# A change to a kernel

A Trainium2 kernel in raw Bass. Each change is traced through the code before it is run; then its result is given, and at the end why.

## The inputs

From the reference program:

~~~python
D_MODEL = 1024
BATCH = 1
SEQ = 512
DEPTH = 2
HEAD_DIM = 64
NSA_HEADS = 8
NSA_KV_GROUPS = 2
NSA_HPG = NSA_HEADS // NSA_KV_GROUPS
CMP_LEN = 32
CMP_STRIDE = 16
CMP_HIDDEN = 256
SEL_BLOCK = 64
SEL_TOPK = 16
WINDOW = 512
NSA_QBLOCK = 64
FORCE_BONUS = 1e4
GLA_HEADS = 4
GLA_DK = 32
GLA_DV = 64
GLA_RANK = 16
GLA_TAU = 16.0
GLA_CHUNK = 64
SG_GROUPS = 4
SG_CH = 64
SG_CHUNK = 128
NSA_W = NSA_HEADS * HEAD_DIM
GLA_W = GLA_HEADS * GLA_DV
SG_W = SG_GROUPS * SG_CH
D_MIX = NSA_W + GLA_W + SG_W
KV_W = NSA_KV_GROUPS * HEAD_DIM
IN_SIZES = (NSA_W, KV_W, KV_W, KV_W, KV_W, KV_W, KV_W, NSA_HEADS * 3,
            GLA_HEADS * GLA_DK, GLA_HEADS * GLA_DK, GLA_W, GLA_RANK, GLA_W, 2 * SG_W)
D_IN = sum(IN_SIZES)
D_FF = -(-8 * D_MODEL // (3 * 256)) * 256
ROPE_THETA = 10000.0
NORM_EPS = 1e-6
DEPTH_2 = 1
GRID_W = 64
CTX_LEN = 256
Q_BLOCK = 128
DIFF_HEADS = 4
DIFF_V_DIM = 2 * HEAD_DIM
DIFF_WIDTH = DIFF_HEADS * DIFF_V_DIM
GQA_Q_HEADS = 8
GQA_KV_HEADS = 2
def setup_inputs(seed=0):
    out = dict(first_inputs(seed))
    for name, value in second_inputs(seed + 1).items():
        if name != "x":
            out[name + "_2"] = value
    return out
def setup_inputs(seed=0):
    import zlib
    import numpy as np
    out = dict(_drawn_inputs(seed))
    spreads = {}
    factors = {'attn_norm': 4.719,
     'cmp_pos_k': 8.0,
     'cmp_pos_v': 3.573,
     'gla_b_up': 5.949,
     'gla_norm': 8.0,
     'sg_ln_g': 8.0,
     'sg_ln_b': 8.0,
     'ffn_norm': 4.953,
     'final_norm': 2.759,
     'b_mod_2': 6.382,
     'norm1_g_2': 8.0,
     'norm2_g_2': 8.0,
     'diff_lq1_2': 8.0,
     'diff_lk1_2': 8.0,
     'diff_lq2_2': 5.757,
     'diff_lk2_2': 3.771,
     'diff_subln_g_2': 8.0,
     'gqa_q_norm_g_2': 8.0,
     'gqa_k_norm_g_2': 8.0,
     'peer_wq_2': 3.835,
     'peer_subkeys_2': 3.808,
     'peer_u_2': 4.279,
     'peer_v_2': 3.805,
     'final_norm_g_2': 2.838}
    for name, (base, spread) in spreads.items():
        noise = np.random.default_rng([zlib.crc32(name.encode()), seed]).standard_normal(out[name].shape)
        drawn = base * np.exp(spread * noise) if base else spread * noise
        out[name] = __import__('jax').numpy.asarray(drawn.astype(out[name].dtype))
    for name, factor in factors.items():
        out[name] = (out[name] * factor).astype(out[name].dtype)
    return out
~~~

## The kernel

This version passes the check below. Parts that the changes do not touch are left out, as marked.

~~~python
import itertools
from contextlib import ExitStack
import numpy as np
import concourse.bass as bass
from concourse import mybir
F32 = mybir.dt.float32
F32R = mybir.dt.float32r
BF16 = mybir.dt.bfloat16
U32 = mybir.dt.uint32
ALU = mybir.AluOpType
ACT = mybir.ActivationFunctionType
AX_X = mybir.AxisListType.X
P = 128
D = 1024
KT = D // P
S = 512
ST = S // P
CTX = 256
HD = 64
DEPTH = 2
# ... lines 21 to 33 left out
TOPK = 16
PH = 8
NKEY = 128
PICKS = PH * TOPK
GT = 2
NAMES = itertools.count()
def sbuf(nc, shape, dt):
    return nc.sbuf_tensor(f"sbuf{next(NAMES)}", shape, dt)
def psum(nc, shape, dt):
    return nc.psum_tensor(f"psum{next(NAMES)}", shape, dt)
class Sems:
    def __init__(self, nc, ctx):
        self.nc, self.ctx = nc, ctx
    def one(self, name, credit=0):
        handle = self.ctx.enter_context(self.nc.semaphore(f"{name}_{next(NAMES)}"))
        self.ctx.callback(self.nc.gpsimd.sem_clear, handle)
        if credit:
            self.nc.gpsimd.sem_inc(handle, credit)
        return handle
    def two(self, name, credit=0):
        return [self.one(name + "0", credit), self.one(name + "1", credit)]
def wait_apart(eng, sem, value, passed):
    eng.wait_ge(sem, value)
    eng.sem_inc(passed, 1)
# ... lines 58 to 64 left out
def split_products(nc, acc, kt, w_high, w_low, x_high, x_low):
    for k in range(kt):
        nc.tensor.matmul(acc, w_high(k), x_high(k), start=(k == 0), stop=False)
        nc.tensor.matmul(acc, w_high(k), x_low(k), start=False, stop=False)
        mm = nc.tensor.matmul(acc, w_low(k), x_high(k), start=False, stop=(k == kt - 1))
    return mm
# ... lines 71 to 79 left out
def load_all(nc, moves):
    with ExitStack() as ctx:
        landed = Sems(nc, ctx).one("copies_landed")
        block = ctx.enter_context(nc.Block())
        @block.sync
        def _(sp):
            for dst, src in moves:
                sp.dma_start(dst, src).then_inc(landed, 16)
            sp.wait_ge(landed, 16 * len(moves))
def rmsnorm(nc, C, src, gain, dst, n=S, shift=None, gain_src=None, high=None, low=None, then_load=None,
            src_landed=None):
    with ExitStack() as ctx:
        sem = Sems(nc, ctx)
        squares = ctx.enter_context(sbuf(nc, [P, KT, S], F32))
        root = ctx.enter_context(sbuf(nc, [P, S], F32))
        inv = ctx.enter_context(sbuf(nc, [P, S], F32))
# ... lines 96 to 98 left out
        block = ctx.enter_context(nc.Block())
        @block.sync
        def _(sp):
            if gain_src is not None:
                sp.dma_start(gain, gain_src).then_inc(gain_landed, 16)
            if then_load is not None:
                then_load(sp)
# ... lines 106 to 119 left out
        def _(pe):
            for k in range(KT):
                pe.wait_ge(squared, k + 1)
                mm = nc.tensor.matmul(total[:, :n], C.ones[:, :], squares[:, k, :n], start=(k == 0), stop=(k == KT - 1))
            mm.then_inc(summed, 1)
        @block.vector
        def _(dve):
            def lower(k):
                dve.wait_ge(highs, k + 1)
                nc.vector.tensor_tensor(low[:, k, :n], dst[:, k, :n], high[:, k, :n].bitcast(F32), ALU.subtract)
# ... lines 130 to 146 left out
def project_add_split(nc, C, weight, kt, x_high, x_low, x, gate=None):
    with ExitStack() as ctx:
        sem = Sems(nc, ctx)
        w = ctx.enter_context(sbuf(nc, [P, kt * P], F32))
        w_high, w_low = [ctx.enter_context(sbuf(nc, [P, 2, kt * P], F32R)) for _ in range(2)]
        acc = ctx.enter_context(psum(nc, [P, 2, S], F32))
        w_landed, high_done, low_done = sem.one("w_landed"), sem.one("high_done"), sem.one("low_done", 1)
        mm_done, added = sem.two("mm_done", 1), sem.two("added", 1)
        block = ctx.enter_context(nc.Block())
        @block.sync
        def _(sp):
            def body(p, s):
                sp.wait_ge(low_done, 2 * p + s + 1)
                sp.dma_start(w[:, :], weight[2 * p + s]).then_inc(w_landed, 16)
            paired(sp, KT, body)
# ... lines 162 to 171 left out
        def _(act):
            def body(p, s):
                act.wait_ge(w_landed, 16 * (2 * p + s) + 16)
                act.wait_ge(mm_done[s], p + 1)
                nc.scalar.activation(w_high[:, s, :], w[:, :], ACT.Copy).then_inc(high_done, 1)
            paired(act, KT, body)
        @block.vector
        def _(dve):
            def split(p, s):
                dve.wait_ge(high_done, 2 * p + s + 1)
                nc.vector.tensor_tensor(w_low[:, s, :], w[:, :], w_high[:, s, :].bitcast(F32),
                                        ALU.subtract).then_inc(low_done, 1)
# ... lines 184 to 192 left out
        sem = Sems(nc, ctx)
        w = ctx.enter_context(sbuf(nc, [P, 2, KT * P], F32))
        w_high, w_low = [ctx.enter_context(sbuf(nc, [P, 2, KT * P], F32R)) for _ in range(2)]
        sig = ctx.enter_context(sbuf(nc, [P, 2, S], F32))
        prod = ctx.enter_context(sbuf(nc, [P, 2, S], F32))
        acc = ctx.enter_context(psum(nc, [P, 4, S], F32))
        w_landed, high_done, gated = sem.two("w_landed"), sem.two("high_done"), sem.two("gated")
        rounded = sem.one("rounded")
        low_done, mm_done = sem.two("low_done", 1), sem.two("mm_done", 1)
        product, kept = sem.two("product", 1), sem.two("kept", 1)
        block = ctx.enter_context(nc.Block())
# ... lines 204 to 212 left out
        def _(sp):
            def body(p, s):
                for j in range(2):
                    sp.wait_ge(low_done[j], 2 * p + s + 1)
                    sp.dma_start(w[:, j, :], weight[j, 2 * p + s]).then_inc(w_landed[j], 16)
            paired(sp, FT, body)
# ... lines 219 to 230 left out
            def split(i, j):
                act.wait_ge(w_landed[j], 16 * i + 16)
                act.wait_ge(mm_done[j], i + 1)
                nc.scalar.activation(w_high[:, j, :], w[:, j, :], ACT.Copy).then_inc(high_done[j], 1)
# ... lines 235 to 243 left out
            def split(i, j):
                dve.wait_ge(high_done[j], i + 1)
                nc.vector.tensor_tensor(w_low[:, j, :], w[:, j, :], w_high[:, j, :].bitcast(F32),
                                        ALU.subtract).then_inc(low_done[j], 1)
# ... lines 248 to 262 left out
    def __init__(self, q, k, v, kind, keys, first_q=False, first_k=False, first_v=False):
        self.q, self.k, self.v, self.kind, self.keys = q, k, v, kind, keys
# ... lines 265 to 279 left out
class Rows:
    def __init__(self, tiles, high, low, n):
        self.tiles, self.high, self.low, self.n = tiles, high, low, n
        self.results, self.used = len(tiles), len(tiles) * KT * P
    def loads(self, w):
        return [(w[:, m * KT * P:(m + 1) * KT * P], tile[0]) for m, tile in enumerate(self.tiles)]
    def finish(self, m):
        return self.tiles[m][1]
class Cols:
    def __init__(self, weight, width, dst, high, low, n):
        self.weight, self.width, self.dst, self.high, self.low, self.n = weight, width, dst, high, low, n
        self.each = min(S // width, n // P)
        self.results, self.used = n // P // self.each, KT * width
# ... lines 293 to 297 left out
    Z = 4
    def __init__(self, nc, ctx, C, units, tables=(None, None, None), tables_landed=None, tables_need=0):
        self.nc, self.C, self.units = nc, C, units
# ... lines 301 to 303 left out
        self.w_landed = Sems(nc, ctx).two("w_landed")
# ... lines 305 to 308 left out
    def load(self, sp, u):
        for dst, src in self.units[u].loads(self.w[:, u % 2, :]):
            sp.dma_start(dst, src).then_inc(self.w_landed[u % 2], 16)
    def run(self, load_next=None):
        nc, C, units, w, Z = self.nc, self.C, self.units, self.w, self.Z
# ... lines 314 to 319 left out
        first = lambda r: results[r][1] == 0
# ... lines 321 to 331 left out
             roped) = [sem.one(x) for x in ("high_done", "low_done", "mm_done", "evacuated", "squared", "summed", "rooted",
                                            "inverted", "normed", "turn_done", "cos_done", "sin_done", "roped")]
# ... lines 334 to 423 left out
                def split(u):
                    used = units[u].used
                    act.wait_ge(self.w_landed[u % 2], self.need[u])
                    if u >= 2:
                        act.wait_ge(mm_done, res0[u - 1])
                    nc.scalar.activation(w_high[:, u % 2, 0:used], w[:, u % 2, 0:used], ACT.Copy).then_inc(high_done, 1)
# ... lines 430 to 456 left out
                def lower(u):
                    used = units[u].used
                    dve.wait_ge(high_done, u + 1)
                    nc.vector.tensor_tensor(w_low[:, u % 2, 0:used], w[:, u % 2, 0:used], w_high[:, u % 2, 0:used].bitcast(F32),
                                            ALU.subtract).then_inc(low_done, 1)
# ... lines 462 to 496 left out
    for _ in range(WARM):
        nc.tensor.matmul(bank[:, :], C.ident_r[:, :], C.ident_r[:, :].unsqueeze(1).to_broadcast([P, S // P, P]),
                         start=True, stop=True)
def attention(nc, C, items, q_src, k_src, v_src, n_q, n_k, n_v, keypad, dv, out, gates=None, own_mask=None, lam=None,
# ... lines 501 to 503 left out
    HALVES = 2 if wide else 1
    NT = ST // HALVES
# ... lines 506 to 517 left out
        sem = Sems(nc, ctx)
        sb = lambda shape, dt=F32: ctx.enter_context(sbuf(nc, shape, dt))
# ... lines 520 to 527 left out
        part = sb([P, 2, NT, dv])
# ... lines 529 to 532 left out
        shifted = ctx.enter_context(psum(nc, [P, 2, S], F32))
# ... lines 534 to 546 left out
        block = ctx.enter_context(nc.Block())
# ... lines 548 to 917 left out
        sem = Sems(nc, ctx)
        ps = ctx.enter_context(psum(nc, [P, 4, S], F32))
        turned, highs, lows = sem.one("turned"), sem.one("highs_made"), sem.one("lows_made")
        block = ctx.enter_context(nc.Block())
        @block.tensor
        def _(pe):
            for c in range(count):
                if c >= 4:
                    pe.wait_ge(lows, c - 3)
                for t in range(ST):
                    mm = nc.tensor.transpose(ps[:, c % 4, t * P:(t + 1) * P], src[:, t, c * P:(c + 1) * P], C.ident[:, :])
                mm.then_inc(turned, 1)
        @block.scalar
        def _(act):
            for c in range(count):
                act.wait_ge(turned, c + 1)
                nc.scalar.activation(high[:, c, :], ps[:, c % 4, :], ACT.Copy).then_inc(highs, 1)
        @block.vector
        def _(dve):
            for c in range(count):
                dve.wait_ge(highs, c + 1)
                nc.vector.tensor_tensor(low[:, c, :], ps[:, c % 4, :], high[:, c, :].bitcast(F32), ALU.subtract).then_inc(lows, 1)
def cast_masks(nc, src_q, src_k, cmp_q, cmp_k):
    with ExitStack() as ctx:
        sem = Sems(nc, ctx)
        q, k = ctx.enter_context(sbuf(nc, [P, ST, 32], F32)), ctx.enter_context(sbuf(nc, [32, S], F32))
        landed, cast = sem.one("landed"), sem.one("cast")
        block = ctx.enter_context(nc.Block())
        @block.sync
        def _(sp):
            sp.dma_start(q[:, :, :], src_q).then_inc(landed, 16)
            sp.dma_start(k[:, :], src_k).then_inc(landed, 16)
        @block.vector
        def _(dve):
            dve.wait_ge(landed, 32)
            nc.vector.tensor_copy(cmp_q[:, :, :], q[:, :, :]).then_inc(cast, 1)
            nc.vector.tensor_copy(cmp_k[:, :], k[:, :]).then_inc(cast, 1)
def gates_and_rank(nc, C, weight, h, gates, rank_d):
    with ExitStack() as ctx:
        sem = Sems(nc, ctx)
        w = ctx.enter_context(sbuf(nc, [P, KT, 40], F32))
        g, r = [ctx.enter_context(sbuf(nc, [40, S], F32)) for _ in range(2)]
        acc = ctx.enter_context(psum(nc, [P, S], F32))
        turned = ctx.enter_context(psum(nc, [P, ST, 24], F32))
        landed, mm_done, made, turn_done, stored = [
            sem.one(x) for x in ("w_landed", "mm_done", "made", "turn_done", "stored")]
        block = ctx.enter_context(nc.Block())
        @block.sync
        def _(sp):
            sp.dma_start(w[:, :, :], weight).then_inc(landed, 16)
            sp.wait_ge(made, 2)
            sp.dma_start(rank_d, r[24:40, :]).then_inc(stored, 16)
            sp.wait_ge(stored, 16)
# ... lines 971 to 981 left out
        def _(act):
            act.wait_ge(mm_done, 1)
            nc.scalar.activation(g[:, :], acc[0:40, :], ACT.Sigmoid).then_inc(made, 1)
            nc.scalar.activation(r[:, :], acc[0:40, :], ACT.Copy).then_inc(made, 1)
            act.wait_ge(turn_done, 1)
            nc.scalar.activation(gates[:, :, :], turned[:, :, :], ACT.Copy)
# ... lines 988 to 990 left out
        sem = Sems(nc, ctx)
        sb = lambda shape: ctx.enter_context(sbuf(nc, shape, F32))
# ... lines 993 to 997 left out
        acc = ctx.enter_context(psum(nc, [P, 2, S], F32))
        acct = ctx.enter_context(psum(nc, [P, S], F32))
        acck = ctx.enter_context(psum(nc, [P, 2, S], F32))
        landed, hid_mm, blocks_made, hidt_made, hid_turned, hid_made, kc_mm, kc_copied, turned, vc_mm, dve_done, roped, vc_made, stored = [
            sem.one(x) for x in ("landed", "hid_mm", "blocks_made", "hidt_made", "hid_turned", "hid_made", "kc_mm", "kc_copied", "turned",
                                 "vc_mm", "parts_made", "roped", "vc_made", "stored")]
        block = ctx.enter_context(nc.Block())
# ... lines 1005 to 1082 left out
class SideBranches:
    H, DK, LEVELS = 4, 32, [1] + GLA_LEVELS
    def __init__(self, nc, ctx, C, A, l, zT, ztok, rank_d, scratch, out):
        self.nc, self.C, self.A, self.l = nc, C, A, l
        self.zT, self.ztok, self.rank_d, self.out = zT, ztok, rank_d, out
        sem = Sems(nc, ctx)
        sb = lambda shape: ctx.enter_context(sbuf(nc, shape, F32))
# ... lines 1090 to 1093 left out
        self.near, self.mask = sb([P, ST * self.H, P]), sb([P, 8, P])
        self.osq = self.qd[:, 0, :, :].rearrange("p h s -> p (h s)")
        self.ssq, self.root, self.inv = sb([P, 16]), sb([P, 16]), sb([P, 16])
# ... lines 1097 to 1127 left out
        A, l, zT, ztok = self.A, self.l, self.zT, self.ztok
# ... lines 1129 to 1140 left out
        if step not in self.fill_at:
# ... lines 1142 to 1181 left out
        nc, C = self.nc, self.C
# ... lines 1183 to 1206 left out
        if step in self.fill_at and self.fill_at[step][1] == "out":
# ... lines 1208 to 1216 left out
        if step in self.fill_at:
# ... lines 1218 to 1313 left out
        half = s // 2
# ... lines 1315 to 1324 left out
    def pool(self, pool, step):
# ... lines 1326 to 1347 left out
        if step == 8:
            pool.wait_ge(self.silu_made, 1)
            nc.gpsimd.tensor_tensor(self.r[:, :, :].rearrange("p t (h d) -> p (t h) d", d=HD),
                                    self.r[:, :, :].rearrange("p t (h d) -> p (t h) d", d=HD),
                                    self.norm[:, :].unsqueeze(1).to_broadcast([P, 16, HD]), ALU.mult).then_inc(self.gained, 1)
# ... lines 1353 to 1361 left out
def modulation(nc, C, cvec, weight, bias, mod):
    n, blocks = 6 * KT, 6 * D // S
    with ExitStack() as ctx:
        sem = Sems(nc, ctx)
        w = ctx.enter_context(sbuf(nc, [P, 2, KT * S], F32))
        c, sc = [ctx.enter_context(sbuf(nc, [P, KT, 2], F32)) for _ in range(2)]
        b = ctx.enter_context(sbuf(nc, [P, n], F32))
        rows = ctx.enter_context(sbuf(nc, [2, 6 * D], F32))
        acc = ctx.enter_context(psum(nc, [P, 2, S], F32))
        turned = ctx.enter_context(psum(nc, [P, S], F32))
        c_landed, c_made, all_turned = sem.one("c_landed"), sem.one("silu_made"), sem.one("all_turned")
        w_landed, mm_done, evacuated = sem.two("w_landed"), sem.two("mm_done", 1), sem.two("evacuated", 1)
        block = ctx.enter_context(nc.Block())
        @block.sync
        def _(sp):
            sp.dma_start(c[:, :, :], cvec).then_inc(c_landed, 16)
            sp.dma_start(b[:, :], bias).then_inc(c_landed, 16)
            def body(p, s):
                sp.wait_ge(mm_done[s], p + 1)
                sp.dma_start(w[:, s, :], weight[2 * p + s]).then_inc(w_landed[s], 16)
            paired(sp, blocks, body)
        @block.scalar
        def _(act):
            act.wait_ge(c_landed, 32)
            nc.scalar.activation(sc[:, :, :], c[:, :, :], ACT.Silu).then_inc(c_made, 1)
        @block.tensor
        def _(pe):
            pe.wait_ge(c_made, 1)
            def body(p, s):
                pe.wait_ge(evacuated[s], p + 1)
                pe.wait_ge(w_landed[s], 16 * p + 16)
# ... lines 1393 to 1395 left out
                mm.then_inc(mm_done[s], 1)
            paired(pe, blocks, body)
            for s in range(2):
                pe.wait_ge(evacuated[s], blocks // 2 + 1)
# ... lines 1400 to 1403 left out
        def _(dve):
            def body(p, s):
                dve.wait_ge(mm_done[s], p + 2)
                nc.vector.tensor_copy(rows[:, bass.ds((2 * p + s) * S, S)], acc[0:2, s, :]).then_inc(evacuated[s], 1)
# ... lines 1408 to 1412 left out
def block2_scalars(nc, C, mod, n1, n2, lqk, g1x, g1c, g2x, lam):
    with ExitStack() as ctx:
        sem = Sems(nc, ctx)
        sb = lambda shape: ctx.enter_context(sbuf(nc, shape, F32))
        n1s, n2s, l, prod, tot, e = sb([P, KT]), sb([P, KT]), sb([P, 4, HD]), sb([P, 2, HD]), sb([P, 2]), sb([P, 2])
        landed, done, exped = sem.one("landed"), sem.one("dve_done"), sem.one("exp_done")
        block = ctx.enter_context(nc.Block())
        @block.sync
        def _(sp):
            sp.dma_start(n1s[:, :], n1).then_inc(landed, 16)
            sp.dma_start(n2s[:, :], n2).then_inc(landed, 16)
            for i in range(4):
                sp.dma_start(l[:, i, :], lqk[i].to_broadcast([P, HD])).then_inc(landed, 16)
        @block.vector
        def _(dve):
            dve.wait_ge(landed, 96)
# ... lines 1429 to 1433 left out
            nc.vector.tensor_reduce(tot[:, :], prod[:, :, :], AX_X, ALU.add).then_inc(done, 1)
            dve.wait_ge(exped, 1)
            nc.vector.tensor_tensor(lam[:, :], e[:, 1:2], e[:, 0:1], ALU.subtract).then_inc(done, 1)
            dve.wait_ge(done, 6)
            nc.vector.tensor_scalar(lam[:, :], lam[:, :], 0.2, None, ALU.subtract).then_inc(done, 1)
        @block.scalar
        def _(act):
            act.wait_ge(done, 5)
            nc.scalar.activation(e[:, :], tot[:, :], ACT.Exp).then_inc(exped, 1)
def turn(nc, C, count, src, take):
    with ExitStack() as ctx:
        sem = Sems(nc, ctx)
        ps = ctx.enter_context(psum(nc, [P, 4, S], F32))
        turned, taken = sem.one("turned"), sem.one("taken")
        block = ctx.enter_context(nc.Block())
        @block.tensor
        def _(pe):
            for i in range(count):
                if i >= 4:
                    pe.wait_ge(taken, i - 3)
                nc.tensor.transpose(ps[:, i % 4, 0:P], src(i), C.ident[:, :]).then_inc(turned, 1)
        @block.vector
        def _(dve):
# ... lines 1457 to 1517 stand in the diff
                    after()
                    for x, x2, v, i in rows:
                        did(nc.vector.max_index(i[:, 0:8], v[:, 0:8], x))
                        did(nc.vector.match_replace(x2, v[:, 0:8], x, -3e38))
                    after()
                    for x, x2, v, i in rows:
                        did(nc.vector.max(v[:, 8:16], x2))
# ... lines 1525 to 1578 stand in the diff
GROUP = 8
def peer_experts(nc, C, hT, h_tok, stream, ids, weights, ut, u, v, u_in, y):
    DENSE = (ST - GT) * P
    GROUPS = DENSE // GROUP
    assert GROUPS == QUARTER
    QUARTERS = NKEY // QUARTER
    ROWS = 2 * GT * PICKS
    EARLY = GROUPS
    tok0 = GT * P
# ... lines 1588 to 1593 left out
    with ExitStack() as ctx:
        sem = Sems(nc, ctx)
        sb = lambda shape, dt=F32: ctx.enter_context(sbuf(nc, shape, dt))
# ... lines 1597 to 1599 left out
        hot, part, equal = sb([P, 2, GROUP, NKEY]), sb([P, 2, GROUP, QUARTER]), sb([P, GROUP, QUARTER])
# ... lines 1601 to 1606 left out
        gathered = [sem.one(f"gathered{r}") for r in range(RING)]
        used = [sem.one(f"used{r}") for r in range(RING)]
        u_landed = [sem.one(f"u_landed{r}") for r in range(HELD)]
        v_landed = [sem.one(f"v_landed{r}") for r in range(HELD)]
        turned, copied, hot_made, parts_made, gates_made, gates_taken, a_made, gelu_done, w_made, y_made = [sem.one(x) for x in (
            "picks_turned", "picks_copied", "hot_made", "parts_made", "gates_made", "gates_taken", "a_made", "gelu_done", "w_made", "y_made")]
        dots_gelu, dots_weighed, summed, y_taken = [sem.one(x) for x in ("dots_gelu", "dots_weighed", "summed", "y_taken")]
        block = ctx.enter_context(nc.Block())
# ... lines 1615 to 1626 left out
        def _(pool):
# ... lines 1628 to 1646 left out
            pool.wait_ge(copied, 2)
# ... lines 1648 to 1652 left out
        def _(pe):
# ... lines 1654 to 1666 left out
            def up(s):
                if s < 2:
                    pe.wait_ge(copied, 2)
# ... lines 1670 to 1789 left out
INPUTS = dict(
    xT=(D, S), gains1=(DEPTH, P, KT), gains2=(DEPTH, P, KT), gain_end=(P, KT),
# ... lines 1792 to 1802 left out
    c_iota=(P, P), c_mask_q=(P, P), c_mask_k=(P, P), c_cmp_q=(P, ST, 32), c_cmp_k=(32, S),
)
def build(nc, A, out, stop=None):
    with ExitStack() as ctx:
        sb = lambda shape, dt=F32: ctx.enter_context(sbuf(nc, shape, dt))
        dram = lambda name, shape: nc.dram_tensor(name, shape, F32).ap()
        class C:
            pass
        C.ones, C.ident, C.neg_ident, C.ones64 = sb([P, P]), sb([P, P]), sb([P, P]), sb([P, P])
        C.ident_b, C.mask_q, C.mask_k = sb([P, P], BF16), sb([P, P], BF16), sb([P, P], BF16)
        C.eps = sb([P, 1])
        C.ident_r = sb([P, P], F32R)
        with ExitStack() as c2:
            sem = Sems(nc, c2)
            landed, made = sem.one("consts_landed"), sem.one("consts_made")
# ... lines 1818 to 1820 left out
            def _(sp):
                for dst, name in ((C.ident, "c_ident"), (C.ones64, "c_ones64"), (mask_q, "c_mask_q"),
                                  (mask_k, "c_mask_k")):
                    sp.dma_start(dst[:, :], A[name]).then_inc(landed, 16)
            @block.vector
            def _(dve):
                nc.vector.memset(C.ones[:, :], 1.0).then_inc(made, 1)
                nc.vector.memset(C.eps[:, :], EPS).then_inc(made, 1)
                dve.wait_ge(landed, 64)
# ... lines 1830 to 1834 left out
        xT, hT = sb([P, KT, S]), sb([P, KT, S])
# ... lines 1836 to 1843 left out
def block1(nc, A, C, xT, hT, keep):
    dram = lambda name, shape: nc.dram_tensor(name, shape, F32).ap()
# ... lines 1846 to 1851 left out
    with nc.Fori(0, DEPTH) as l:
        with ExitStack() as ctx:
            heads, w1_landed = ctx.enter_context(sbuf(nc, [P, ST, D], F32)), Sems(nc, ctx).two("w1_landed")
            w1_first = heads[:, :, :].rearrange("p t (a c) -> p (t a) c", c=256)
            with ExitStack() as c2:
                sb = lambda shape, dt=F32: c2.enter_context(sbuf(nc, shape, dt))
                gain, cos, sin, rot = sb([P, KT]), sb([P, S]), sb([P, S]), sb([P, P])
                h_high, h_low = sb([P, KT, S], F32R), sb([P, KT, S], F32R)
# ... lines 1860 to 1868 left out
                projection = Projection(nc, c2, C, units, (cos, sin, rot), tables_landed, 48)
                def load_ahead(sp):
                    projection.load(sp, 0)
                    projection.load(sp, 1)
                    for dst, src in ((cos, "c_cos"), (sin, "c_sin"), (rot, "c_rot")):
                        sp.dma_start(dst[:, :], A[src]).then_inc(tables_landed, 16)
                rmsnorm(nc, C, xT, gain[:, :], hT, gain_src=A["gains1"][l], high=h_high, low=h_low, then_load=load_ahead)
                projection.run(lambda sp: sp.dma_start(w1_first, A["cw1"][l, 0]).then_inc(w1_landed[0], 16))
            gates_and_rank(nc, C, A["w_small"][l], hT, gates, rank_d)
            c2 = ctx.enter_context(ExitStack())
# ... lines 1879 to 1892 left out
            def v_src(v):
                b, g = v // 2, v % 2
                cols = slice(vcol[b] + g * HD, vcol[b] + (g + 1) * HD) if b else None
# ... lines 1896 to 1899 left out
            h_high, h_low = [ctx.enter_context(sbuf(nc, [P, KT, S], F32R)) for _ in range(2)]
            turn_back(nc, C, heads, KT, h_high, h_low)
            project_add_split(nc, C, A["w_out"][l], KT, lambda k: h_high[:, k, :], lambda k: h_low[:, k, :], xT)
        with ExitStack() as ctx:
            a_high, a_low = [ctx.enter_context(sbuf(nc, [P, FT, S], F32R)) for _ in range(2)]
            with ExitStack() as c2:
                gain, h_high, h_low = [c2.enter_context(sbuf(nc, *x)) for x in (([P, KT], F32), ([P, KT, S], F32R),
                                                                                ([P, KT, S], F32R))]
                rmsnorm(nc, C, xT, gain[:, :], hT, gain_src=A["gains2"][l], high=h_high, low=h_low)
                ffn_up(nc, C, A["w_ffn"][l], h_high, h_low, a_high, a_low)
            project_add_split(nc, C, A["w_down"][l], FT, lambda k: a_high[:, k, :], lambda k: a_low[:, k, :], xT)
        nc.all_engine_barrier()
    with ExitStack() as ctx:
        gain = ctx.enter_context(sbuf(nc, [P, KT], F32))
        rmsnorm(nc, C, xT, gain[:, :], hT, gain_src=A["gain_end"])
    load_all(nc, [(xT[:, :, :], hT[:, :, :])])
def block2(nc, A, C, xT, hT):
    dram = lambda name, shape: nc.dram_tensor(name, shape, F32).ap()
# ... lines 1918 to 1924 stand in the diff
        g1x, g1c, g2x, lam = sb([P, KT]), sb([P, KT]), sb([P, KT]), sb([P, 1])
        modulation(nc, C, A["cvec"], A["w_mod"], A["b_mod"], mod)
        block2_scalars(nc, C, mod, A["n1"], A["n2"], A["lqk"], g1x, g1c, g2x, lam)
        part = lambda j, v: mod[:, j * KT:(j + 1) * KT, v]
        with ExitStack() as c2:
            sb2 = lambda shape, dt=F32: c2.enter_context(sbuf(nc, shape, dt))
            cos, sin, rot, gqg, gkg = sb2([P, S]), sb2([P, S]), sb2([P, P]), sb2([P, 1]), sb2([P, 1])
            h_high, h_low = sb2([P, KT, S], F32R), sb2([P, KT, S], F32R)
            c_high, c_low = sb2([P, KT, CTX], F32R), sb2([P, KT, CTX], F32R)
# ... lines 1934 to 1947 left out
            projection = Projection(nc, c2, C, units, (cos, sin, rot), tables_landed, 80)
            with ExitStack() as c3:
                ctxT = c3.enter_context(sbuf(nc, [P, KT, CTX], F32))
                def load_ahead(sp):
                    for k in range(KT):
                        sp.dma_start(ctxT[:, k, :], A["ctxT"][k * P:(k + 1) * P, :]).then_inc(ctx_landed, 16)
                    projection.load(sp, 0)
                    projection.load(sp, 1)
                    for dst, src in ((cos, "c_cos2"), (sin, "c_sin2"), (rot, "c_rot2"), (gqg, "gq_g"), (gkg, "gk_g")):
                        sp.dma_start(dst[:, :], A[src]).then_inc(tables_landed, 16)
# ... lines 1958 to 1961 left out
        with ExitStack() as c2:
            mixed = c2.enter_context(sbuf(nc, [P, ST, D], F32))
            attention(nc, C, [Item(m, m, m // 2, "full", N2, True, True, m % 2 == 0) for m in range(8)],
                      lambda m: qr[m * HD:(m + 1) * HD, :], lambda m: kr[m * HD:(m + 1) * HD, :],
                      lambda v: tokens(v * P, P), 8, 8, 4, N2, P, mixed, lam=lam, subln=A["subln"])
            attention(nc, C, [Item(h, h // 4, h // 4, "full", N2, True, h % 4 == 0, h % 4 == 0) for h in range(8)],
                      lambda h: qr[512 + h * HD:512 + (h + 1) * HD, :], lambda g: kr[512 + g * HD:512 + (g + 1) * HD, :],
                      lambda g: tokens(512 + g * HD, HD), 8, 2, 2, N2, HD, mixed[:, :, 512:1024])
            h_high, h_low = [c2.enter_context(sbuf(nc, [P, KT, S], F32R)) for _ in range(2)]
# ... lines 1971 to 1990 stand in the diff
                t, cols, k, toks = at(i)
                return nc.vector.tensor_copy(h_tok[:, t, cols], tile)
            turn(nc, C, GT * KT, lambda i: hT[:, at(i)[2], at(i)[3]], to_tokens)
            peer_experts(nc, C, hT, h_tok, stream, ids, weights, A["peer_ut"], A["peer_u"], A["peer_v"], u_in, yt)
            def add_back(dve, i, tile):
                t, cols, k, toks = at(i)
                return nc.vector.scalar_tensor_tensor(xT[:, k, toks], tile, mod[:, 5 * KT + k, 0:1], xT[:, k, toks],
                                                      ALU.mult, ALU.add)
            turn(nc, C, ST * KT, lambda i: (yt, u_in)[at(i)[0] // GT][:, at(i)[0] % GT, at(i)[1]], add_back)
# ... lines 2000 to 2002 left out
def constants():
# ... lines 2004 to 2017 left out
    def table(pos, half):
        inv = (1.0 / (f(10000.0) ** (np.arange(half, dtype=f) / f(half)))).astype(f)
        ang = (pos.astype(f)[None, :] * inv[:, None]).astype(f)
        return np.concatenate([np.cos(ang)] * 2).astype(f), np.concatenate([np.sin(ang)] * 2).astype(f)
    pos = np.arange(S)
# ... lines 2023 to 2036 left out
    c["c_iota"] = np.tile(np.arange(P, dtype=f), (P, 1))
# ... lines 2038 to 2088 left out
    a["wq"] = tiles(I["peer_wq_2"][0])
# ... lines 2090 to 2100 left out
    for n, shape in INPUTS.items():
# ... lines 2102 to 2107 left out
~~~

## The check

Each version is built for the chip and then run in the instruction-level simulator with its race detector on. The run must end, and the outputs must be finite and agree with the reference within bounds. A version can fail by a data race, a semaphore race, a deadlock, NaN or inf, wrong values, a read of memory that it has not written, or a refusal by the build. The simulator fills memory that was never written with NaN and refuses most reads of bytes that still belong to an earlier tile.

## Change 1, to the kernel above

~~~diff
--- before.py
+++ after.py
@@ -1457,61 +1457,109 @@
             for i in range(count):
                 dve.wait_ge(turned, i + 1)
                 take(dve, i, ps[:, i % 4, 0:P]).then_inc(taken, 1)
-def peer_pick(nc, C, qT, keys, stream, ids, weights):
-    T = TOPK
-    with ExitStack() as ctx:
-        sem = Sems(nc, ctx)
-        sb = lambda shape, dt=F32: ctx.enter_context(sbuf(nc, shape, dt))
-        q, kk = sb([P, 2, S]), sb([P, 2, NKEY])
-        sc, sc2 = sb([P, 2, ST, NKEY]), sb([P, 2, ST, NKEY])
-        val, idx, idf = sb([P, 2, ST, T]), sb([P, 2, ST, T], U32), sb([P, 2, ST, T])
-        cand, cand2 = sb([P, ST, T * T]), sb([P, ST, T * T])
-        best, pos, half, halff = sb([P, ST, T]), sb([P, ST, T], U32), sb([P, 2, ST, T], U32), sb([P, 2, ST, T])
-        hot = sb([P, ST * T, T])
-        hot2 = sb([P, ST * T, T])
-        found, exps, tot, inv, shifted = sb([P, 2, ST * T]), sb([P, ST, T]), sb([P, ST]), sb([P, ST]), sb([P, ST, T])
-        ps = ctx.enter_context(psum(nc, [P, 2, S], F32))
-        landed, exp_done, dve_done, passed = [sem.one(x) for x in ("landed", "exp_done", "dve_done", "waits_passed")]
-        mm_done, copied, topped = [sem.one(x, 1) for x in ("mm_done", "copied", "topped")]
-        block = ctx.enter_context(nc.Block())
-        SHIFT_AT = 2 * ST * 5 + 1 + ST * 5 + 1
-        STEPS = SHIFT_AT + 2 + 1 + 6 + 3 + 3
-        @block.sync
-        def _(sp):
-            with sp.Fori(0, PH) as h:
-                sp.wait_ge(mm_done, h + 1)
-                for p in range(2):
-                    sp.dma_start(q[:, p, :], qT[bass.ds((2 * h + p) * P, P), :]).then_inc(landed, 16)
-                    sp.dma_start(kk[:, p, :], keys[2 * h + p]).then_inc(landed, 16)
-        @block.tensor
-        def _(pe):
-            with pe.Fori(0, PH) as h:
-                pe.wait_ge(landed, 64 * h + 64)
-                pe.wait_ge(copied, 2 * h + 1)
-                for p in range(2):
-                    for t in range(ST):
-                        mm = nc.tensor.matmul(ps[:, p, t * P:(t + 1) * P], q[:, p, t * P:(t + 1) * P], kk[:, p, :],
-                                              start=True, stop=True)
-                mm.then_inc(mm_done, 1)
-        @block.scalar
-        def _(act):
-            with act.Fori(0, PH) as h:
-                act.wait_ge(mm_done, h + 2)
-                act.wait_ge(topped, h + 1)
-                for p in range(2):
-                    nc.scalar.activation(sc[:, p, :, :], ps[:, p, :].rearrange("p (t n) -> p t n", t=ST),
-                                         ACT.Copy).then_inc(copied, 1)
-                act.wait_ge(dve_done, STEPS * h + SHIFT_AT)
-                nc.scalar.activation(exps[:, :, :], shifted[:, :, :], ACT.Exp).then_inc(exp_done, 1)
-        @block.vector
-        def _(dve):
-            with dve.Fori(0, PH) as h:
+class QueryPicks:
+    T, Z, NEAR, KEPT = TOPK, 4, 4, 112
+    def __init__(self, nc, ctx, C, A, high, low):
+        self.nc, self.C, self.A, self.high, self.low = nc, C, A, high, low
+        self.w = ctx.enter_context(sbuf(nc, [P, 2, 2 * KT * P], F32))
+        self.w_landed = Sems(nc, ctx).two("w_landed")
+    def load(self, sp, h):
+        for m in range(2):
+            sp.dma_start(self.w[:, h % 2, m * KT * P:(m + 1) * KT * P], self.A["wq"][2 * h + m]
+                         ).then_inc(self.w_landed[h % 2], 16)
+    def run(self, stream, ids, weights, iota, iota_landed):
+        nc, C, A, w, T, Z, KEPT = self.nc, self.C, self.A, self.w, self.T, self.Z, self.KEPT
+        with ExitStack() as ctx:
+            sem = Sems(nc, ctx)
+            sb = lambda shape, dt=F32: ctx.enter_context(sbuf(nc, shape, dt))
+            w_high, w_low = [sb([P, 2, 2 * KT * P], F32R) for _ in range(2)]
+            z, kk = sb([P, Z, S]), sb([P, 2, 2, NKEY])
+            sc, sc2 = sb([P, 2, 2, ST, NKEY]), sb([P, 2, ST, NKEY])
+            val, idx, idf = sb([P, 2, ST, T]), sb([P, 2, ST, T], U32), sb([P, 2, ST, T])
+            cand, cand2 = sb([P, ST, KEPT]), sb([P, ST, KEPT])
+            best, pos, parts = sb([P, ST, T]), sb([P, ST, T], U32), sb([P, 2, ST, T], U32)
+            posf, partf, near, edge, place = sb([P, ST, T]), sb([P, 2, ST, T]), sb([P, ST, T]), sb([P, ST, T]), sb([P, 2, ST, T])
+            hot, hot2 = sb([P, ST * T, T]), sb([P, ST * T, T])
+            found, tot, inv = sb([P, 2, ST * T]), sb([P, ST]), sb([P, ST])
+            shifted, exps = sb([P, 2, ST, T]), sb([P, 2, ST, T])
+            acc = ctx.enter_context(psum(nc, [P, 4, S], F32))
+            ps = ctx.enter_context(psum(nc, [P, 2, S], F32))
+            (keys_landed, high_done, low_done, mm_done, evacuated, scored, copied, topped, was_shifted, exp_done, did_step
+             ) = [sem.one(x) for x in ("keys_landed", "high_done", "low_done", "mm_done", "evacuated", "scored", "copied",
+                                       "topped", "was_shifted", "exp_done", "did_step")]
+            block = ctx.enter_context(nc.Block())
+            @block.sync
+            def _(sp):
+                for h in range(PH):
+                    if h >= 2:
+                        sp.wait_ge(scored, h - 1)
+                    for p in range(2):
+                        sp.dma_start(kk[:, h % 2, p, :], A["keys"][2 * h + p]).then_inc(keys_landed, 16)
+                    if h + 2 < PH:
+                        sp.wait_ge(low_done, h + 1)
+                        self.load(sp, h + 2)
+            @block.tensor
+            def _(pe):
+                for h in range(PH):
+                    s = h % 2
+                    pe.wait_ge(low_done, h + 1)
+                    for m in range(2):
+                        r = 2 * h + m
+                        if r >= 4:
+                            pe.wait_ge(evacuated, r - 3)
+                        at = lambda k: slice((m * KT + k) * P, (m * KT + k + 1) * P)
+                        split_products(nc, acc[:, r % 4, :], KT, lambda k: w_high[:, s, at(k)], lambda k: w_low[:, s, at(k)],
+                                       lambda k: self.high[:, k, :], lambda k: self.low[:, k, :]).then_inc(mm_done, 1)
+                    pe.wait_ge(evacuated, 2 * h + 2)
+                    pe.wait_ge(keys_landed, 32 * (h + 1))
+                    if h:
+                        pe.wait_ge(copied, 2 * h)
+                    for p in range(2):
+                        for t in range(ST):
+                            mm = nc.tensor.matmul(ps[:, p, t * P:(t + 1) * P], z[:, (2 * h + p) % Z, t * P:(t + 1) * P],
+                                                  kk[:, s, p, :], start=True, stop=True)
+                    mm.then_inc(scored, 1)
+            @block.scalar
+            def _(act):
+                def split(h):
+                    act.wait_ge(self.w_landed[h % 2], 32 * (h // 2 + 1))
+                    if h >= 2:
+                        act.wait_ge(mm_done, 2 * (h - 1))
+                    nc.scalar.activation(w_high[:, h % 2, :], w[:, h % 2, :], ACT.Copy).then_inc(high_done, 1)
+                def exponentials(h):
+                    act.wait_ge(was_shifted, h + 1)
+                    nc.scalar.activation(exps[:, h % 2, :, :], shifted[:, h % 2, :, :], ACT.Exp).then_inc(exp_done, 1)
+                split(0)
+                for h in range(PH):
+                    if h + 1 < PH:
+                        split(h + 1)
+                    for m in range(2):
+                        r = 2 * h + m
+                        act.wait_ge(mm_done, r + 1)
+                        if r >= Z:
+                            act.wait_ge(scored, (r - Z) // 2 + 1)
+                        nc.scalar.activation(z[:, r % Z, :], acc[:, r % 4, :], ACT.Copy).then_inc(evacuated, 1)
+                    act.wait_ge(scored, h + 1)
+                    if h >= 2:
+                        act.wait_ge(topped, h - 1)
+                    for p in range(2):
+                        nc.scalar.activation(sc[:, h % 2, p, :, :], ps[:, p, :].rearrange("p (t n) -> p t n", t=ST),
+                                             ACT.Copy).then_inc(copied, 1)
+                    if h:
+                        exponentials(h - 1)
+                exponentials(PH - 1)
+            @block.vector
+            def _(dve):
                 step = [0]
                 def did(op):
                     step[0] += 1
-                    op.then_inc(dve_done, 1)
+                    op.then_inc(did_step, 1)
                 def after():
-                    wait_apart(dve, dve_done, STEPS * h + step[0], passed)
+                    dve.wait_ge(did_step, step[0])
+                def lower(h):
+                    dve.wait_ge(high_done, h + 1)
+                    nc.vector.tensor_tensor(w_low[:, h % 2, :], w[:, h % 2, :], w_high[:, h % 2, :].bitcast(F32),
+                                            ALU.subtract).then_inc(low_done, 1)
                 def top16(rows):
                     for x, x2, v, i in rows:
                         did(nc.vector.max(v[:, 0:8], x))
@@ -1525,54 +1573,80 @@
                     after()
                     for x, x2, v, i in rows:
                         did(nc.vector.max_index(i[:, 8:16], v[:, 8:16], x2))
-                wait_apart(dve, copied, 2 * h + 3, passed)
-                top16([(sc[:, p, t, :], sc2[:, p, t, :], val[:, p, t, :], idx[:, p, t, :])
-                       for p in range(2) for t in range(ST)])
-                after()
-                did(nc.vector.tensor_copy(idf[:, :, :, :], idx[:, :, :, :]))
-                after()
-                nc.vector.tensor_tensor(cand[:, :, :].rearrange("p t (a b) -> p t a b", a=T),
-                                        val[:, 0, :, :].unsqueeze(3).to_broadcast([P, ST, T, T]),
-                                        val[:, 1, :, :].unsqueeze(2).to_broadcast([P, ST, T, T]),
-                                        ALU.add).then_inc(topped, 1)
-                wait_apart(dve, topped, h + 2, passed)
-                top16([(cand[:, t, :], cand2[:, t, :], best[:, t, :], pos[:, t, :]) for t in range(ST)])
-                after()
-                did(nc.vector.tensor_tensor(shifted[:, :, :], best[:, :, :], best[:, :, 0:1].to_broadcast([P, ST, T]),
-                                            ALU.subtract))
-                did(nc.vector.tensor_scalar(half[:, 0, :, :], pos[:, :, :], 4, None, ALU.logical_shift_right))
-                did(nc.vector.tensor_scalar(half[:, 1, :, :], pos[:, :, :], T - 1, None, ALU.bitwise_and))
-                after()
-                did(nc.vector.tensor_copy(halff[:, :, :, :], half[:, :, :, :]))
-                for p in range(2):
+                def sums(a0, a1, b, at):
+                    n = (a1 - a0) * b
+                    did(nc.vector.tensor_tensor(cand[:, :, at:at + n].rearrange("p t (a b) -> p t a b", b=b),
+                                                val[:, 0, :, a0:a1].unsqueeze(3).to_broadcast([P, ST, a1 - a0, b]),
+                                                val[:, 1, :, 0:b].unsqueeze(2).to_broadcast([P, ST, a1 - a0, b]), ALU.add))
+                def places():
+                    did(nc.vector.tensor_scalar(parts[:, 0, :, :], pos[:, :, :], 4, None, ALU.logical_shift_right))
+                    did(nc.vector.tensor_scalar(parts[:, 1, :, :], pos[:, :, :], 2, None, ALU.logical_shift_right))
+                    did(nc.vector.tensor_copy(posf[:, :, :], pos[:, :, :]))
                     after()
-                    did(nc.vector.tensor_tensor(hot[:, :, :],
-                                                halff[:, p, :, :].rearrange("p t k -> p (t k)").unsqueeze(2)
+                    did(nc.vector.tensor_copy(partf[:, :, :, :], parts[:, :, :, :]))
+                    after()
+                    did(nc.vector.scalar_tensor_tensor(place[:, 0, :, :], partf[:, 1, :, :], 12.0, partf[:, 0, :, :],
+                                                       ALU.subtract, ALU.max))
+                    after()
+                    did(nc.vector.tensor_scalar(edge[:, :, :], place[:, 0, :, :], 4.0, 48.0, ALU.mult, ALU.add))
+                    after()
+                    did(nc.vector.scalar_tensor_tensor(near[:, :, :], place[:, 0, :, :], 16.0, edge[:, :, :], ALU.mult, ALU.min))
+                    after()
+                    did(nc.vector.tensor_tensor(place[:, 1, :, :], posf[:, :, :], near[:, :, :], ALU.subtract))
+                    after()
+                def look_up(p):
+                    did(nc.vector.tensor_tensor(hot[:, :, :], place[:, p, :, :].rearrange("p t k -> p (t k)").unsqueeze(2)
                                                 .to_broadcast([P, ST * T, T]),
-                                                C.iota[:, 0:T].unsqueeze(1).to_broadcast([P, ST * T, T]), ALU.is_equal))
+                                                iota[:, 0:T].unsqueeze(1).to_broadcast([P, ST * T, T]), ALU.is_equal))
                     after()
                     did(nc.vector.tensor_tensor(hot2[:, :, :].rearrange("p (t k) a -> p t k a", t=ST),
                                                 hot[:, :, :].rearrange("p (t k) a -> p t k a", t=ST),
                                                 idf[:, p, :, :].unsqueeze(2).to_broadcast([P, ST, T, T]), ALU.mult))
                     after()
                     did(nc.vector.tensor_reduce(found[:, p, :], hot2[:, :, :], AX_X, ALU.add))
-                after()
-                cols = bass.ds(h * T, T)
-                first, rest = slice(0, GT * T), slice(GT * T, ST * T)
-                tiled = lambda x: x.rearrange("p (t k) -> p t k", k=T)
-                did(nc.vector.scalar_tensor_tensor(stream[:, :, cols], tiled(found[:, 0, first]), float(NKEY),
-                                                   tiled(found[:, 1, first]), ALU.mult, ALU.add))
-                for p in range(2):
-                    did(nc.vector.tensor_copy(ids[:, p, :, cols], tiled(found[:, p, rest])))
-                dve.wait_ge(exp_done, h + 1)
-                did(nc.vector.tensor_reduce(tot[:, :], exps[:, :, :], AX_X, ALU.add))
-                after()
-                did(nc.vector.reciprocal(inv[:, :], tot[:, :]))
-                after()
-                did(nc.vector.tensor_tensor(weights[:, :, cols], exps[:, :, :],
-                                            inv[:, :].unsqueeze(2).to_broadcast([P, ST, T]), ALU.mult))
-                after()
-                assert step[0] == STEPS, (step[0], STEPS)
+                    after()
+                def keep(h):
+                    cols = slice(h * T, (h + 1) * T)
+                    first, rest = slice(0, GT * T), slice(GT * T, ST * T)
+                    tiled = lambda x: x.rearrange("p (t k) -> p t k", k=T)
+                    did(nc.vector.scalar_tensor_tensor(stream[:, :, cols], tiled(found[:, 0, first]), float(NKEY),
+                                                       tiled(found[:, 1, first]), ALU.mult, ALU.add))
+                    for p in range(2):
+                        did(nc.vector.tensor_copy(ids[:, p, :, cols], tiled(found[:, p, rest])))
+                def weigh(h):
+                    dve.wait_ge(exp_done, h + 1)
+                    did(nc.vector.tensor_reduce(tot[:, :], exps[:, h % 2, :, :], AX_X, ALU.add))
+                    after()
+                    did(nc.vector.reciprocal(inv[:, :], tot[:, :]))
+                    after()
+                    did(nc.vector.tensor_tensor(weights[:, :, h * T:(h + 1) * T], exps[:, h % 2, :, :],
+                                                inv[:, :].unsqueeze(2).to_broadcast([P, ST, T]), ALU.mult))
+                lower(0)
+                for h in range(PH):
+                    if h + 1 < PH:
+                        lower(h + 1)
+                    dve.wait_ge(copied, 2 * h + 2)
+                    top16([(sc[:, h % 2, p, t, :], sc2[:, p, t, :], val[:, p, t, :], idx[:, p, t, :])
+                           for p in range(2) for t in range(ST)])
+                    after()
+                    nc.vector.tensor_copy(idf[:, :, :, :], idx[:, :, :, :]).then_inc(topped, 1)
+                    sums(0, self.NEAR, T, 0)
+                    sums(self.NEAR, T, 4, self.NEAR * T)
+                    after()
+                    top16([(cand[:, t, :], cand2[:, t, :], best[:, t, :], pos[:, t, :]) for t in range(ST)])
+                    after()
+                    nc.vector.tensor_tensor(shifted[:, h % 2, :, :], best[:, :, :],
+                                            best[:, :, 0:1].to_broadcast([P, ST, T]), ALU.subtract).then_inc(was_shifted, 1)
+                    places()
+                    dve.wait_ge(topped, h + 1)
+                    if h == 0:
+                        dve.wait_ge(iota_landed, 16)
+                    look_up(0)
+                    look_up(1)
+                    keep(h)
+                    if h:
+                        weigh(h - 1)
+                weigh(PH - 1)
 RING = 8
 HELD = 3
 QUARTER = 32
@@ -1918,7 +1992,6 @@
     N2 = CTX + S
     ytok = dram("ytok", (N2, Y2_COLS))
     qr, kr = dram("qr", (1024, S)), dram("kr", (640, N2))
-    qp = dram("qp", (2048, S))
     with ExitStack() as ctx:
         sb = lambda shape, dt=F32: ctx.enter_context(sbuf(nc, shape, dt))
         mod = sb([P, 6 * KT, 2])
@@ -1971,20 +2044,21 @@
             turn_back(nc, C, mixed, KT, h_high, h_low)
             project_add_split(nc, C, A["w2_out"], KT, lambda k: h_high[:, k, :], lambda k: h_low[:, k, :], xT,
                               gate=part(2, 0))
-            tiles_q = [(A["wq"][i], "plain", None, qp[i * P:(i + 1) * P, :]) for i in range(2 * PH)]
-            projection = Projection(nc, c2, C, [Rows(tiles_q[i:i + 2], h_high, h_low, S) for i in range(0, 2 * PH, 2)])
-            def load_ahead(sp):
-                projection.load(sp, 0)
-                projection.load(sp, 1)
-            rmsnorm(nc, C, xT, g2x, hT, shift=part(3, 0), high=h_high, low=h_low, then_load=load_ahead)
-            projection.run()
         with ExitStack() as c2:
             sb2 = lambda shape, dt=F32: c2.enter_context(sbuf(nc, shape, dt))
             stream, ids = sb2([P, GT, PICKS], U32), sb2([P, 2, ST - GT, PICKS])
             weights = sb2([P, ST, PICKS])
             C.iota = sb2([P, P])
-            load_all(nc, [(C.iota[:, :], A["c_iota"])])
-            peer_pick(nc, C, qp, A["keys"], stream, ids, weights)
+            with ExitStack() as c3:
+                h_high, h_low = [c3.enter_context(sbuf(nc, [P, KT, S], F32R)) for _ in range(2)]
+                iota_landed = Sems(nc, c3).one("iota_landed")
+                picks = QueryPicks(nc, c3, C, A, h_high, h_low)
+                def load_ahead(sp):
+                    picks.load(sp, 0)
+                    picks.load(sp, 1)
+                    sp.dma_start(C.iota[:, :], A["c_iota"]).then_inc(iota_landed, 16)
+                rmsnorm(nc, C, xT, g2x, hT, shift=part(3, 0), high=h_high, low=h_low, then_load=load_ahead)
+                picks.run(stream, ids, weights, C.iota, iota_landed)
             h_tok, yt, u_in = sb2([P, GT, D]), sb2([P, GT, D]), sb2([P, HELD, D])
             at = lambda i: (i // KT, slice(i % KT * P, (i % KT + 1) * P), i % KT, slice(i // KT * P, (i // KT + 1) * P))
             def to_tokens(dve, i, tile):
~~~

### Trace

1. Hunks in order.
 - `peer_pick` (a `Fori` over 8 heads, reading `qp` from DRAM) becomes `QueryPicks`, unrolled, with the query projection inside. New buffers include `w`, `w_high`, `w_low`, `z` (4 slots), `kk` (2 slots), `sc` (2 slots), `cand` of 112, `shifted` and `exps` (2 slots). PSUM is `acc` (4 banks) and `ps` (2 banks). Semaphores include `keys_landed`, `scored`, `evacuated`, `was_shifted`, `did_step`.
 - The DVE body keeps `top16`, and gains `lower`, `sums`, `places`, `look_up`, `keep`, `weigh`.
 - The `qp` DRAM tensor goes.
 - `block2` drops the `Rows` projection and `load_all` of iota. `load_ahead` now loads heads 0 and 1 of `wq` and iota.

2. Does the shorter candidate list keep the top 16? A pair (a, b) of sorted lists can be in the top 16 only if (a+1)(b+1) <= 16. For a >= 4 that gives b <= 2, and 4 columns are kept. The size is 4*16 + 12*4 = 112 = `KEPT`. The positions stay row-major, so ties keep their order.

3. Does `places` invert the position? The row is max(pos>>4, (pos>>2)-12). At pos 0 it is 0; at 63, max(3, 3) = 3; at 64, 4; at 80, max(5, 8) = 8; at 111, max(6, 15) = 15. The start is min(16a, 4a+48): a=3 gives 48, a=4 gives 64, a=15 gives 108. So pos 111 gives column 3. The arithmetic is right, and every dependent pair has an `after()` between.

4. Weights. `load(0)` and `load(1)` use separate semaphores, two DMAs of 16 each. `split(h)` waits for 32*(h//2+1). `load(h+2)` follows `sp.wait_ge(low_done, h + 1)`, and `lower(h)` waited for `high_done`, which followed the landing. So the earlier loads of the same parity are finished when new ones are issued. `w_high` reuse is held by `mm_done >= 2(h-1)`, and `w_low` reuse follows through `high_done`.

5. PSUM and `z`. `acc[:, r % 4]` is rewritten at r=4 after `evacuated >= 1`. `z` slot 0 is rewritten at r=4 after `scored >= 1`. `ps` at h=1 waits for `copied >= 2`, both ACT reads of head 0. `sc` at h=2 waits for `topped >= 1`, and the increment sits on the `idf` copy after an `after()` that covers all reads of `sc`. Six banks are used. No overlap appears.

6. DVE buffers. The `idf` copy is not counted in `did_step`; `dve.wait_ge(topped, h + 1)` precedes its reader, and also precedes the next head's write of `idx`. `shifted` slot h%2 is rewritten at head h after `weigh(h-2)` waited for `exp_done >= h-1`, which covers ACT's read. `exps` slot h%2 is written after `was_shifted >= h+1`, issued after waits that cover `weigh(h-2)`. `best` is read by the `shifted` subtract, which has no `did_step`; the next head's `max` writes `best` many DVE operations later, after waits on later operations of that engine. The Trainium skill calls the VectorE queue strict FIFO, so those waits on later operations cover the subtract too, and this write-after-read is weakly suspect only.

7. Deadlock? Head 0: ACT splits 0 and 1, DVE lowers 0 and 1, PE projects, ACT evacuates, PE scores, ACT copies, DVE picks. Head 1: ACT `split(2)` needs `load(2)`, which needs `low_done >= 1`, and `mm_done >= 2`; both are past. Its `exponentials(0)` needs head 0's subtract, which needed only `copied >= 2`. Last trip: `exponentials(7)` needs `was_shifted >= 8`, then `weigh(7)`. No cycle.

8. Keys. The sync lines are:
 `if h >= 2: sp.wait_ge(scored, h - 1)`
 `sp.dma_start(kk[:, h % 2, p, :], A["keys"][2 * h + p]).then_inc(keys_landed, 16)`
 `sp.wait_ge(low_done, h + 1)`.
 Trip 0 issues two key DMAs, waits for `low_done >= 1`, and loads weights. Trip 1 has no `scored` wait and issues two more key DMAs on the same `keys_landed`. PE at head 0 does `pe.wait_ge(keys_landed, 32 * (h + 1))`, that is 32. Can the increments of head 1's keys help to reach 32? It needs something that proves head 0's keys landed before trip 1 issues. `low_done >= 1` comes from `lower(0)`, whose chain is `high_done` and `w_landed`; it says nothing about `kk`. So four DMAs, 64 increments, can be in flight together against a wait for 32.

9. Could queue order close it? All four are on the sync queue. The Trainium skill's DMA page says completion is not FIFO per issuing engine, and that two DMAs in flight sharing one semaphore can satisfy the earlier threshold with the later one's early engine completions; it asks for one semaphore per slot in flight. So no order is owed.

10. Later trips: at h=2 sync waits for `scored >= 1`, so head 0's keys are done, but head 1's may still be in flight, as `scored >= 1` follows only the wait for 32. The wait for 64 at head 1 can then be met by head 2's increments too. The replaced code issued a head's keys only after `mm_done`, itself after the wait for every earlier landing; that protection went with the block. The two slots of `kk` protect the bytes from being overwritten but not the count.

11. iota and space. `iota_landed` has one DMA of 16, and DVE waits for 16 before `look_up(0)`. Later users run after this block. SBUF: weights and splits 48 KiB, `h_high`/`h_low` 32, `z` 8, `sc`/`sc2` 12, `hot` pair 8, the rest about 12, with `xT`/`hT` 32 and the picks' outputs about 6: roughly 160 KiB, clear of the limit.

12. Weighing. The arithmetic, PSUM, slots and progress hold. The one fault is `keys_landed`, which has increments of two heads in flight, so the wait for 32 can be met by different increments. The data race on `kk` would be its consequence; the semaphore is the first thing to be reported. The `best` reuse ranks far below. The forecast is a semaphore race.

Verdict before the run: it fails with a semaphore race (chance of passing: 20 in 100).

### Result

The version failed with a semaphore race.

~~~text
SemaphoreRace: PE (I-9698) waits for semaphore $101 keys_landed_590 >= 32, which can be met by SP (I-9605) (incremented it to 16), SP (I-9606) (incremented it to 32) and also by SP (I-9610) (incremented it to 48), SP (I-9611) (incremented it to 64): on hardware the wait may pass after either.
~~~

## Trying a fix

Steps 8 to 10 found this: PE I-9698 is head 0's wait for keys_landed >= 32. SP I-9605 and I-9606 bring head 0's keys, I-9610 and I-9611 head 1's. Each kk slot needs its own semaphore and count.

~~~diff
--- before.py
+++ after.py
@@ -1485,6 +1485,7 @@
             acc = ctx.enter_context(psum(nc, [P, 4, S], F32))
             ps = ctx.enter_context(psum(nc, [P, 2, S], F32))
-            (keys_landed, high_done, low_done, mm_done, evacuated, scored, copied, topped, was_shifted, exp_done, did_step
-             ) = [sem.one(x) for x in ("keys_landed", "high_done", "low_done", "mm_done", "evacuated", "scored", "copied",
+            keys_landed = sem.two("keys_landed")
+            (high_done, low_done, mm_done, evacuated, scored, copied, topped, was_shifted, exp_done, did_step
+             ) = [sem.one(x) for x in ("high_done", "low_done", "mm_done", "evacuated", "scored", "copied",
                                        "topped", "was_shifted", "exp_done", "did_step")]
             block = ctx.enter_context(nc.Block())
@@ -1495,5 +1496,5 @@
                         sp.wait_ge(scored, h - 1)
                     for p in range(2):
-                        sp.dma_start(kk[:, h % 2, p, :], A["keys"][2 * h + p]).then_inc(keys_landed, 16)
+                        sp.dma_start(kk[:, h % 2, p, :], A["keys"][2 * h + p]).then_inc(keys_landed[h % 2], 16)
                     if h + 2 < PH:
                         sp.wait_ge(low_done, h + 1)
@@ -1512,5 +1513,5 @@
                                        lambda k: self.high[:, k, :], lambda k: self.low[:, k, :]).then_inc(mm_done, 1)
                     pe.wait_ge(evacuated, 2 * h + 2)
-                    pe.wait_ge(keys_landed, 32 * (h + 1))
+                    pe.wait_ge(keys_landed[s], 32 * (h // 2 + 1))
                     if h:
                         pe.wait_ge(copied, 2 * h)
~~~

Heads 0 and 1 now count apart. Head h reuses its slot's semaphore only after scored >= h - 1, which follows PE's wait for head h - 2, so each threshold 32 * (h // 2 + 1) has one set of increments. Every slot reaches 128 over four heads. One more semaphore is used and no new wait can form a cycle. The remaining risk is a fault hidden behind this one, such as the reuse of best, which looks ordered by later waits. Chance of passing: 86 in 100.

The patched version passed the check.

The run confirms that the patched version passes the check; it was not run on a chip. The patch cures the fault: each `kk` slot has its own count, and `scored` separates a slot's reloads. It gives up no overlap and costs one more semaphore. One shared semaphore could also do, with sync waiting for `32 * h` on it before head h's key loads, but then two heads' keys would no longer be in flight together.

## Why change 1 failed

The deciding rule is on the Trainium skill's DMA page: completion is not FIFO per issuing engine, and DMAs in flight on one semaphore can fill an earlier count, so each in-flight slot needs its own. Before the change, sync's `mm_done` wait, behind PE's `landed` wait, kept one head's loads in flight at a time. A chip could be harmed: PE could score with keys that have not landed (not run on a chip).

The trace in hindsight. The forecast was right. Step 8 decided it, with step 9 closing the queue-order defence. Step 10 is false where it says "so head 0's keys are done": by step 8, `scored >= 1` follows only a wait for 32 that head 1's increments can help to meet, so head 0's keys may still be in flight. For the same reason its last sentence is too strong on the bytes: head 2's loads into slot 0 may be issued while head 0's are still writing it. What step 10 says of the replaced code holds. The open doubt on `best` in step 6 stands unchanged in the patched version, so the check accepts it; that settles nothing about a chip.

To carry over. When a reworked loop prefetches two slots by DMA, check that each slot's loads raise their own semaphore, or that a wait proves the earlier loads landed before the next ones are issued on the shared one.
